# Rescheduled LN1 pipeline in stage O and a split, earlier-draining last tile in stage F2 with LN2

A Trainium2 kernel in raw Bass for eight cores, reviewed for correctness before it was run.

## The reference

~~~python
import jax, jax.numpy as jnp
from jax import lax
import numpy as np
D_MODEL = 1024
BATCH = 1
SEQ = 16384
DEPTH = 1
W_A = 3 * D_MODEL // 2
CONV_K = 3
CHUNK = 128
DH_B = 128
H_B = D_MODEL // DH_B
W_B = H_B * DH_B
D_FF = 4 * D_MODEL
N_PROJ = 3 * W_A + 2 * W_B + 2 * D_MODEL
LN_EPS = 1e-5
ALPHA = (2.0 * DEPTH) ** 0.25
BETA = (8.0 * DEPTH) ** -0.25
OFF_BA = 0
OFF_CA = OFF_BA + W_A
OFF_HA = OFF_CA + W_A
OFF_UB = OFF_HA + W_A
OFF_VB = OFF_UB + W_B
OFF_GA = OFF_VB + W_B
OFF_GB = OFF_GA + D_MODEL
kernel_name = "hybrid_shortconv_gmlp_deepnorm_encoder"
def _layernorm(x, g, b):
    xf = x.astype(jnp.float32)
    mu = jnp.mean(xf, axis=-1, keepdims=True)
    var = jnp.mean(jnp.square(xf - mu), axis=-1, keepdims=True)
    y = (xf - mu) * lax.rsqrt(var + LN_EPS) * g.astype(jnp.float32) + b.astype(jnp.float32)
    return y.astype(x.dtype)
def _centred_depthwise_conv(h, w):
    hp = jnp.pad(h, ((0, 0), (1, 1), (0, 0)))
    return hp[:, :-2, :] * w[0] + hp[:, 1:-1, :] * w[1] + hp[:, 2:, :] * w[2]
def _spatial_gate(u, v, g, b, w_s, b_s):
    bsz = v.shape[0]
    s = v.shape[1]
    n_chunks = s // CHUNK
    v = _layernorm(v, g, b)
    vc = v.reshape(bsz, n_chunks, CHUNK, H_B, DH_B)
    mixed = jnp.einsum('hij,bcjhd->bcihd', w_s, vc)
    mixed = mixed + jnp.transpose(b_s)[None, None, :, :, None]
    return u * mixed.reshape(bsz, s, W_B)
def setup_inputs(seed: int = 0) -> dict:
    key = jax.random.key(seed)
    ks = jax.random.split(key, 20)
    L = DEPTH
    def nrm(k, shape, scale):
        return jax.random.normal(k, shape, jnp.float32) * scale
    return {
        "x": nrm(ks[0], (BATCH, SEQ, D_MODEL), 1.0),
        "w_in": nrm(ks[1], (L, D_MODEL, N_PROJ), D_MODEL ** -0.5),
        "b_gate": nrm(ks[2], (L, 2 * D_MODEL), 0.02),
        "conv_w": nrm(ks[3], (L, CONV_K, W_A), CONV_K ** -0.5),
        "v_norm_g": 1.0 + nrm(ks[4], (L, W_B), 0.02),
        "v_norm_b": nrm(ks[5], (L, W_B), 0.02),
        "w_s": nrm(ks[6], (L, H_B, CHUNK, CHUNK), CHUNK ** -0.5),
        "b_s": 1.0 + nrm(ks[7], (L, H_B, CHUNK), 0.02),
        "w_pa": nrm(ks[8], (L, W_A, D_MODEL), W_A ** -0.5),
        "w_pb": nrm(ks[9], (L, W_B, D_MODEL), W_B ** -0.5),
        "w_o": nrm(ks[10], (L, D_MODEL, D_MODEL), BETA * D_MODEL ** -0.5),
        "ln1_g": 1.0 + nrm(ks[11], (L, D_MODEL), 0.02),
        "ln1_b": nrm(ks[12], (L, D_MODEL), 0.02),
        "w_ff1": nrm(ks[13], (L, D_MODEL, D_FF), BETA * D_MODEL ** -0.5),
        "w_ff2": nrm(ks[14], (L, D_FF, D_MODEL), BETA * D_FF ** -0.5),
        "ln2_g": 1.0 + nrm(ks[15], (L, D_MODEL), 0.02),
        "ln2_b": nrm(ks[16], (L, D_MODEL), 0.02),
    }
def reference(x, w_in, b_gate, conv_w, v_norm_g, v_norm_b, w_s, b_s, w_pa, w_pb, w_o,
              ln1_g, ln1_b, w_ff1, w_ff2, ln2_g, ln2_b):
    for l in range(DEPTH):
        p = jnp.einsum('bsd,dn->bsn', x, w_in[l])
        b_a = p[:, :, OFF_BA:OFF_CA]
        c_a = p[:, :, OFF_CA:OFF_HA]
        h_a = p[:, :, OFF_HA:OFF_UB]
        u_b = p[:, :, OFF_UB:OFF_VB]
        v_b = p[:, :, OFF_VB:OFF_GA]
        gates = jax.nn.sigmoid(p[:, :, OFF_GA:N_PROJ] + b_gate[l])
        g_a = gates[:, :, :D_MODEL]
        g_b = gates[:, :, D_MODEL:]
        a = b_a * _centred_depthwise_conv(c_a * h_a, conv_w[l])
        bb = _spatial_gate(jax.nn.gelu(u_b), jax.nn.gelu(v_b), v_norm_g[l], v_norm_b[l],
                           w_s[l], b_s[l])
        y_a = jnp.einsum('bsc,cd->bsd', a, w_pa[l])
        y_b = jnp.einsum('bsc,cd->bsd', bb, w_pb[l])
        mix = jnp.einsum('bsd,de->bse', g_a * y_a + g_b * y_b, w_o[l])
        x = _layernorm(ALPHA * x + mix, ln1_g[l], ln1_b[l])
        hid = jnp.square(jax.nn.relu(jnp.einsum('bsd,df->bsf', x, w_ff1[l])))
        ffn = jnp.einsum('bsf,fd->bsd', hid, w_ff2[l])
        x = _layernorm(ALPHA * x + ffn, ln2_g[l], ln2_b[l])
    return x
~~~

## The kernel before

This version passed the check below.

Parts that the change does not touch are left out, as marked.

~~~python
import numpy as np
import concourse.bass as bass
import concourse.mybir as mybir
from concourse.bass_utils import run_bass_kernel_spmd
F32 = mybir.dt.float32
BF16 = mybir.dt.bfloat16
I32 = mybir.dt.int32
AF = mybir.ActivationFunctionType
ALU = mybir.AluOpType
NCORES = 8
D = 1024
SEQ = 16384
TOK = SEQ // NCORES
T = 1024
ST = TOK // T
W_A = 1536
D_FF = 4096
N_PROJ = 8704
OFF_BA, OFF_CA, OFF_HA, OFF_UB, OFF_VB, OFF_GA, OFF_GB = 0, 1536, 3072, 4608, 5632, 6656, 7680
LN_EPS = 1e-5
ALPHA = float(2.0 ** 0.25)
NS = 8
NT4 = 5
NT2 = 4
N_WARM = 10
NORM_LAG = 5
LB_MID = 2
LB_END = 6
CV_CW0, CV_CW1, CV_CW2, CV_BGA, CV_BGB, CV_VG, CV_VB, CV_L1G, CV_L1B = 0, 12, 24, 36, 44, 52, 60, 68, 76
NCV = 84
def weight_blocks():
    blocks = []
    def add(name, k0, nk, cols):
        blocks.append((name, k0, nk, cols))
        return len(blocks) - 1
    p = {"A": [None] * 6, "U": [None] * 4, "YZ": [], "F1": [], "F2": [[], []]}
    def add_a(g):
        ch = ((OFF_CA + g * 256, 256), (OFF_HA + g * 256, 256))
        lo = add("w_in", 0, 4, ch)
        hi = add("w_in", 4, 4, ch)
        p["A"][g] = (lo, hi, add("w_in", 0, 8, ((OFF_BA + g * 256, 256),)))
    def add_u(g):
        p["U"][g] = add("w_in", 0, 8, ((OFF_UB + g * 256, 256),))
    for g in range(5):
        add_a(g)
# ... lines 46 to 50 left out
    for g in range(4):
        c = ((g * 256, 256),)
        p["YZ"].append((
            add("w_pa", 0, 6, c),
            add("w_pa", 6, 6, c),
            add("w_in", 0, 8, ((OFF_GA + g * 256, 256),)),
            add("w_pb", 0, 8, c),
            add("w_in", 0, 8, ((OFF_GB + g * 256, 256),)),
        ))
    p["F1"] = [add("w_ff1", 0, 8, ((g * 256, 256),)) for g in range(16)]
    for h in range(2):
        p["F2"][h] = [add("w_ff2", q * 4, 4, ((h * 512, 512),)) for q in range(8)]
    return blocks, p
W_BLOCKS, W_PLAN = weight_blocks()
NBLK = len(W_BLOCKS)
class Buf:
    def __init__(self, accum=False):
        self.w = {}
        self.r = {}
        self.accum = accum
def _merge(d, tok):
    k = id(tok[0])
    if k not in d or d[k][1] < tok[1]:
        d[k] = tok
def deps(reads, writes):
    toks = []
    for b in reads:
        toks += list(b.w.values())
    for b in writes:
        if b.accum:
            continue
        toks += list(b.w.values())
        toks += list(b.r.values())
    return toks
def commit(tok, reads, writes):
    for b in reads:
        _merge(b.r, tok)
    for b in writes:
        if b.accum:
            _merge(b.w, tok)
        else:
            b.w = {id(tok[0]): tok}
            b.r = {}
class Q:
# ... lines 95 to 100 left out
    def wait(self, toks):
        need = {}
        for t in toks:
            sem, v = t
            if self.name == "pe" and sem is self.sem:
                continue
            k = id(sem)
            if self.seen.get(k, 0) >= v:
                continue
            if k not in need or need[k][1] < v:
                need[k] = (sem, v)
        for sem, v in need.values():
            self.seen[id(sem)] = v
            self.items.append(lambda e, sem=sem, v=v: e.wait_ge(sem, v))
    def run(self, fn):
        self.cnt += 1
        sem = self.sem
        self.items.append(lambda e, fn=fn, sem=sem: fn(e).then_inc(sem, 1))
        return (sem, self.cnt)
    def run_nomark(self, fn):
        self.items.append(lambda e, fn=fn: fn(e))
    def dma(self, out, in_, semst):
        semst[1] += 16
        sem = semst[0]
        self.items.append(lambda e, out=out, in_=in_, sem=sem: e.dma_start(out=out, in_=in_).then_inc(sem, 16))
        return (sem, semst[1])
def build_program():
    nc = bass.Bass("TRN2", target_bir_lowering=False)
    x_d = nc.dram_tensor("x", [TOK, D], F32, kind="ExternalInput").ap()
    xh_d = nc.dram_tensor("xhT", [128, ST * 16], F32, kind="ExternalInput").ap()
    xT_d = nc.dram_tensor("xT", [ST * 128, 8 * T], F32, kind="ExternalInput").ap()
    wb_d = nc.dram_tensor("wblk", [NBLK * 128, 2048], F32, kind="ExternalInput").ap()
    wg_d = nc.dram_tensor("wbig", [2 * 128, 8192], F32, kind="ExternalInput").ap()
    cv_d = nc.dram_tensor("colvecs", [128, NCV], F32, kind="ExternalInput").ap()
    wsT_d = nc.dram_tensor("wsT", [128, 1024], F32, kind="ExternalInput").ap()
    bs_d = nc.dram_tensor("bsrow", [1, 1024], F32, kind="ExternalInput").ap()
    g2_d = nc.dram_tensor("ln2g", [1, 1024], F32, kind="ExternalInput").ap()
    b2_d = nc.dram_tensor("ln2b", [1, 1024], F32, kind="ExternalInput").ap()
    g1_d = nc.dram_tensor("ln1g", [1, 1024], F32, kind="ExternalInput").ap()
    b1_d = nc.dram_tensor("ln1b", [1, 1024], F32, kind="ExternalInput").ap()
    y_d = nc.dram_tensor("y", [TOK, D], F32, kind="ExternalOutput").ap()
    from contextlib import ExitStack
    es = ExitStack()
    with es:
        def sb(name, shape, dt):
            return es.enter_context(nc.sbuf_tensor(name, shape, dt))
        def semaphore(name):
            return es.enter_context(nc.semaphore(name))
        regP = sb("regP", [128, 32768], BF16)
        regQ = sb("regQ", [128, 8192], F32)
        regR = sb("regR", [128, 8, T], BF16)
        ring = sb("ring", [128, NS, 2048], BF16)
        bigW = sb("bigW", [128, 8, 1024], BF16)
        t4t = [sb(f"t4_{i}", [128, 1032], F32) for i in range(NT4)]
        t2t = [sb(f"t2_{i}", [128, 512], F32) for i in range(NT2)]
        Cc = sb("Cc", [128, 8, 128], F32)
        g2rep = sb("g2rep", [128, 1024], F32)
        b2rep = sb("b2rep", [128, 1024], F32)
        wsTb = sb("wsTb", [128, 8, 128], BF16)
        identb = sb("identb", [128, 128], BF16)
        ones = sb("ones", [128, 128], F32)
        hx = sb("hx", [128, 12, 2 * ST], F32)
        colv = sb("colv", [128, NCV], F32)
        chalf = sb("chalf", [128, 2], F32)
        xhT = sb("xhTs", [128, ST * 16], BF16)
        NSTAT = 6
        statt = [sb(f"stat{i}", [128, 32], F32) for i in range(NSTAT)]
        st1t = [sb(f"st1_{i}", [128, 8], F32) for i in range(8)]
        st2t = [sb(f"st2_{i}", [128, 16], F32) for i in range(8)]
        ps = es.enter_context(nc.psum_tensor("ps", [128, 8, 512], F32))
        a_sb = regP[:, 0:12288].rearrange("p (k n) -> p k n", k=12)
        bb_sb = regP[:, 12288:20480].rearrange("p (k n) -> p k n", k=8)
        vn_sb = regP[:, 20480:28672].rearrange("p (k n) -> p k n", k=8)
        z_sb = regP[:, 20480:28672].rearrange("p (k n) -> p k n", k=8)
        hid = regP[:, 0:32768].rearrange("p (k n) -> p k n", k=32)
        xT = regR
        x1Tb = regR
        rq = [regQ[:, i * 1024:(i + 1) * 1024] for i in range(8)]
        xbt = [regP[:, 28672 + i * 1024:28672 + (i + 1) * 1024] for i in range(3)]
        junk = regP[:, 31744:32768]
        psb = ps[:].rearrange("p b n -> p (b n)").bitcast(BF16).rearrange("p (b k n) -> p b k n", b=8, k=8)
        pe = Q("pe", semaphore("s_pe"))
        act = Q("act", semaphore("s_act"))
        dve = Q("dve", semaphore("s_dve"))
        pool = Q("pool", semaphore("s_pool"))
        sp = Q("sp", semaphore("s_sp"))
        def OP(q, fn, reads=(), writes=()):
            for b in reads:
                b.open = False
            q.wait(deps(reads, writes))
            tok = q.run(fn)
            commit(tok, reads, writes)
            return tok
        deferred = []
        def tick():
            ready = []
            for d in deferred:
                d[0] -= 1
                if d[0] <= 0:
                    ready.append(d)
            for d in ready:
                deferred.remove(d)
            for d in ready:
                d[1]()
        def defer(n, fn):
            deferred.append([n, fn])
        def flush_deferred():
            while deferred:
                d = deferred.pop(0)
                d[1]()
        def PEG(fns, reads, writes, do_tick=True):
            pe.wait(deps(reads, writes))
            for f in fns[:-1]:
                pe.run_nomark(f)
            tok = pe.run(fns[-1])
            commit(tok, reads, writes)
            for b in writes:
# ... lines 218 to 220 left out
            return tok
        def DMA(q, out, in_, semst, reads=(), writes=()):
            q.wait(deps(reads, writes))
            tok = q.dma(out, in_, semst)
            commit(tok, reads, writes)
            return tok
        def mm(out, l, r, st, sp_):
            return lambda e: e.matmul(out, lhsT=l, rhs=r, start=st, stop=sp_)
        def tr(out, in_):
            return lambda e: e.transpose(out=out, in_=in_, identity=identb[:])
        bankB = [Buf() for _ in range(8)]
        cur = [0]
        nbanks = [8]
        slowc = [0]
        def nb():
            i = cur[0] % nbanks[0]
            cur[0] = (i + 1) % nbanks[0]
            assert not getattr(bankB[i], "open", False), "PSUM bank re-allocated before its reader was emitted"
            return i
        def nb_slow():
            i = 6 + slowc[0] % 2
            slowc[0] += 1
            assert not getattr(bankB[i], "open", False), "PSUM bank re-allocated before its reader was emitted"
            return i
        def nb2():
# ... lines 246 to 249 left out
            cur[0] = (i + 2) % nbanks[0]
            assert not getattr(bankB[i], "open", False) and not getattr(bankB[i + 1], "open", False), "PSUM bank re-allocated before its reader was emitted"
            return i
        class Tmp:
            def __init__(self, t, name):
                self.t = t
                self.B = Buf()
                self.ld = [semaphore("ld_" + name), 0]
                self.st = [semaphore("st_" + name), 0]
        T4 = [Tmp(t, f"t4_{i}") for i, t in enumerate(t4t)]
        xbB = [Buf() for _ in range(3)]
        junkB = Buf()
        rqB = [Buf() for _ in range(8)]
        rq_ld = [[semaphore(f"ld_rq{i}"), 0] for i in range(8)]
        rq_st = [[semaphore(f"st_rq{i}"), 0] for i in range(8)]
        st1B = [Buf() for _ in range(8)]
        st2B = [Buf() for _ in range(8)]
        T2 = [Tmp(t, f"t2_{i}") for i, t in enumerate(t2t)]
        c4 = [0]
# ... lines 269 to 278 left out
        class GvTmp:
            def __init__(self, i):
                self.t = rq[i]
                self.B = rqB[i]
                self.i = i
        GV = [GvTmp(i) for i in range(8)]
        cg = [0]
        def gvbuf():
            r = GV[cg[0] % 8]
            cg[0] += 1
            return r
        statB = [Buf() for _ in range(NSTAT)]
        def nstat():
            i = cs[0] % NSTAT
            cs[0] += 1
            return statt[i], statB[i]
        xTB = [Buf() for _ in range(4)]
        w0B = [Buf() for _ in range(4)]
        w0_sem = [[semaphore(f"w0_{i}"), 0] for i in range(4)]
        hxB = Buf()
        warmB = Buf()
        aB = [[Buf(), Buf()] for _ in range(12)]
        vnB = [Buf() for _ in range(8)]
        bbB = [[Buf(), Buf()] for _ in range(8)]
        zB = [[Buf(), Buf()] for _ in range(8)]
        x1bB = [Buf() for _ in range(8)]
        hidB = [[Buf(), Buf()] for _ in range(32)]
        memB = Buf(accum=True)
        colvB = Buf(accum=True)
        xhTB = Buf(accum=True)
        wsTbB = Buf(accum=True)
        CcB = Buf(accum=True)
        g2B = Buf(accum=True)
        b2B = Buf(accum=True)
        bigWB = Buf()
        bigW_sem = [semaphore("bigw"), 0]
        sem_xh = [semaphore("ld_xh"), 0]
        sem_ws = [semaphore("ld_ws"), 0]
        sem_cv = [semaphore("ld_cv"), 0]
        sem_g2 = [semaphore("ld_g2"), 0]
        sem_b2 = [semaphore("ld_b2"), 0]
        slotB = [Buf() for _ in range(NS)]
        slot_sem = [[semaphore(f"slot{i}"), 0] for i in range(NS)]
        blocks = [(i, spec[2], sum(n for _, n in spec[3])) for _ in range(ST) for i, spec in enumerate(W_BLOCKS)]
# ... lines 323 to 335 left out
        def blk(i):
# ... lines 337 to 339 left out
            return slotB[s], ring[:, s, 0:nk * ncol].rearrange("p (k n) -> p k n", k=nk)
        def release(i):
            assert i not in released
            released.add(i)
# ... lines 344 to 356 left out
        xT_sem = [[semaphore(f"xT{c}"), 0] for c in range(4)]
# ... lines 358 to 423 left out
        def first_group():
# ... lines 425 to 444 left out
            WBB, WB = blk(2)
# ... lines 446 to 482 left out
        def stage_A(st):
            nbanks[0] = 6
            if st == 0:
                first_group()
                sp.wait([(pe.sem, pe.cnt)])
                cc_fn.append(setup_Cc())
            for ca in range(2 if st == 0 else 0, 12):
                g, j = ca // 2, ca % 2
                ilo, ihi, ib = plan[st]["A"][g]
                LOB, LO = blk(ilo)
                HIB, HI = blk(ihi)
                WBB, WB = blk(ib)
                js = slice(j * 128, (j + 1) * 128)
                hc = t4()
                cv = t4()
                for half in range(2):
                    hs = slice(half * 512, (half + 1) * 512)
                    halo = st == 0 and half == 1
                    if halo:
                        bx = nb()
                    bks = []
                    for kind in range(2):
                        cols = slice(kind * 256 + j * 128, kind * 256 + (j + 1) * 128)
                        b = nb()
                        bks.append(b)
                        fns = []
                        for kc in range(8):
                            W = LO if kc < 4 else HI
                            fns.append(mm(ps[:, b, :], W[:, kc % 4, cols], xT[:, kc, hs], kc == 0, kc == 7))
                            if halo:
                                fns.append(xh_mm(bx, 4 * kind, W, cols, kc))
                        PEG(fns, reads=[LOB, HIB] + ([xhTB] if halo else []) + xTB, writes=[bankB[b]] + ([bankB[bx]] if halo else []))
                    if j == 1 and half == 1:
                        release(ilo)
                        release(ihi)
                    ch_out(bks[0], bks[1], half, hc)
                    if halo:
# ... lines 520 to 523 left out
                for half in range(2):
                    hs = slice(half * 512, (half + 1) * 512)
                    bbk = nb_slow()
                    PEG([mm(ps[:, bbk, :], WB[:, kc, js], xT[:, kc, hs], kc == 0, kc == 7) for kc in range(8)],
                        reads=[WBB] + xTB, writes=[bankB[bbk]])
                    b_out(ca, half, bbk, cv)
                if j == 1:
                    release(ib)
                side_work(st, ca, 3)
        def v_unit(st, tt):
            if True:
                ts_ = slice(tt * 128, (tt + 1) * 128)
                b0 = nb2()
                fns = []
                for kc in range(8):
                    fns.append(mm(ps[:, b0, :], xT[:, kc, ts_], bigW[:, kc, 0:512], kc == 0, kc == 7))
                    fns.append(mm(ps[:, b0 + 1, :], xT[:, kc, ts_], bigW[:, kc, 512:1024], kc == 0, kc == 7))
                PEG(fns, reads=[bigWB] + xTB, writes=[bankB[b0], bankB[b0 + 1]])
                gv = gvbuf()
                OP(act, lambda e, b0=b0, gv=gv: e.activation(out=gv.t[:, 0:1024].rearrange("p (a b) -> p a b", a=2), in_=ps[:, b0:b0 + 2, :], func=AF.Gelu_apprx_tanh),
                   reads=[bankB[b0], bankB[b0 + 1]], writes=[gv.B])
                stt_, sB, rc = ln_stats([gv.t[:, 0:512], gv.t[:, 512:1024]], [gv.B])
                def norm(gv=gv, tt=tt, stt_=stt_, rc=rc, sB=sB):
                    OP(act, lambda e: e.activation(out=vn_sb[:, tt, :], in_=gv.t[:, 0:1024], func=AF.Identity, scale=stt_[:, rc:rc + 1], bias=stt_[:, 21:22]),
                       reads=[gv.B, sB], writes=[vnB[tt]])
                defer(NORM_LAG, norm)
        def su_unit(st, h, half):
            if True:
                iu = plan[st]["U"][h // 2]
                UB, U = blk(iu)
                js = slice((h % 2) * 128, (h % 2 + 1) * 128)
                if True:
                    hs = slice(half * 512, (half + 1) * 512)
                    bs_ = nb()
                    PEG([mm(ps[:, bs_, c * 128:(c + 1) * 128], vn_sb[:, half * 4 + c, h * 128:(h + 1) * 128], wsTb[:, h, :], True, True) for c in range(4)],
                        reads=[wsTbB] + [vnB[half * 4 + c] for c in range(4)], writes=[bankB[bs_]])
                    bu = nb()
                    PEG([mm(ps[:, bu, :], U[:, kc, js], xT[:, kc, hs], kc == 0, kc == 7) for kc in range(8)],
                        reads=[UB] + xTB, writes=[bankB[bu]])
                    gu = t2()
                    m = t2()
                    OP(act, lambda e, bu=bu, gu=gu: e.activation(out=gu.t[:, :], in_=ps[:, bu, :], func=AF.Gelu_apprx_tanh),
                       reads=[bankB[bu]], writes=[gu.B])
                    OP(dve, lambda e, bs_=bs_, m=m, h=h: e.scalar_tensor_tensor(out=m.t[:, :].rearrange("p (c i) -> p c i", c=4), in0=ps[:, bs_, :].rearrange("p (c i) -> p c i", c=4),
                                                                                scalar=colv[:, CV_VG + h:CV_VG + h + 1], in1=Cc[:, h:h + 1, :].broadcast_to([128, 4, 128]),
                                                                                op0=ALU.mult, op1=ALU.add),
                       reads=[bankB[bs_], CcB, colvB], writes=[m.B])
                    OP(dve, lambda e, m=m, gu=gu, h=h, hs=hs: e.tensor_tensor(out=bb_sb[:, h, hs], in0=m.t[:, :], in1=gu.t[:, :], op=ALU.mult),
                       reads=[m.B, gu.B], writes=[bbB[h][half]])
                if h % 2 == 1 and half == 1:
                    release(iu)
        def stage_YZ(st):
            nbanks[0] = 8
            for oc in range(8):
# ... lines 578 to 581 left out
                PBB, PB = blk(ipb)
                GAB, GA = blk(iga)
                GBB, GB = blk(igb)
                js = slice(j * 128, (j + 1) * 128)
                for half in range(2):
                    hs = slice(half * 512, (half + 1) * 512)
                    bya = nb()
                    PEG([mm(ps[:, bya, :], (PA0[:, ca, js] if ca < 6 else PA1[:, ca - 6, js]), a_sb[:, ca, hs], ca == 0, ca == 11) for ca in range(12)],
                        reads=[PA0B, PA1B] + [aB[ca][half] for ca in range(12)], writes=[bankB[bya]])
                    if j == 1 and half == 1:
                        release(ipa0)
                        release(ipa1)
                    bga = nb()
                    PEG([mm(ps[:, bga, :], GA[:, kc, js], xT[:, kc, hs], kc == 0, kc == 7) for kc in range(8)],
                        reads=[GAB] + xTB, writes=[bankB[bga]])
                    if j == 1 and half == 1:
                        release(iga)
                    byb = nb()
                    PEG([mm(ps[:, byb, :], PB[:, h, js], bb_sb[:, h, hs], h == 0, h == 7) for h in range(8)],
                        reads=[PBB] + [bbB[h][half] for h in range(8)], writes=[bankB[byb]])
                    if j == 1 and half == 1:
                        release(ipb)
                    bgb = nb()
                    PEG([mm(ps[:, bgb, :], GB[:, kc, js], xT[:, kc, hs], kc == 0, kc == 7) for kc in range(8)],
                        reads=[GBB] + xTB, writes=[bankB[bgb]])
                    if j == 1 and half == 1:
                        release(igb)
                    sga = t2()
                    sgb = t2()
                    OP(act, lambda e, bga=bga, sga=sga, oc=oc: e.activation(out=sga.t[:, :], in_=ps[:, bga, :], func=AF.Sigmoid, bias=colv[:, CV_BGA + oc:CV_BGA + oc + 1]),
                       reads=[bankB[bga], colvB], writes=[sga.B])
                    OP(act, lambda e, bgb=bgb, sgb=sgb, oc=oc: e.activation(out=sgb.t[:, :], in_=ps[:, bgb, :], func=AF.Sigmoid, bias=colv[:, CV_BGB + oc:CV_BGB + oc + 1]),
                       reads=[bankB[bgb], colvB], writes=[sgb.B])
                    OP(dve, lambda e, bya=bya, sga=sga: e.tensor_tensor(out=sga.t[:, :], in0=ps[:, bya, :], in1=sga.t[:, :], op=ALU.mult),
                       reads=[bankB[bya], sga.B], writes=[sga.B])
                    OP(dve, lambda e, byb=byb, sgb=sgb: e.tensor_tensor(out=sgb.t[:, :], in0=ps[:, byb, :], in1=sgb.t[:, :], op=ALU.mult),
                       reads=[bankB[byb], sgb.B], writes=[sgb.B])
                    OP(dve, lambda e, sga=sga, sgb=sgb, oc=oc, hs=hs: e.tensor_tensor(out=z_sb[:, oc, hs], in0=sga.t[:, :], in1=sgb.t[:, :], op=ALU.add),
                       reads=[sga.B, sgb.B], writes=[zB[oc][half]])
        def load_x(st):
            for tt in range(8):
                r0 = st * T + tt * 128
                DMA(sp, rq[tt], x_d[r0:r0 + 128, :], rq_ld[tt], writes=[rqB[tt]])
            g1, b1 = t4(), t4()
            DMA(sp, g1.t[:, 0:1024], g1_d.broadcast_to([128, 1024]), g1.ld, writes=[g1.B])
            DMA(sp, b1.t[:, 0:1024], b1_d.broadcast_to([128, 1024]), b1.ld, writes=[b1.B])
            return g1, b1
        def affine(tt, out, outB, b1):
            s1 = st1t[tt]
            OP(dve, lambda e: e.scalar_tensor_tensor(out=out, in0=rq[tt], scalar=s1[:, 4:5], in1=b1.t[:, 0:1024], op0=ALU.mult, op1=ALU.add),
               reads=[rqB[tt], st1B[tt], b1.B], writes=[outB])
        def stage_O(st, g1, b1):
            def head(tt):
                ts_ = slice(tt * 128, (tt + 1) * 128)
                half = tt // 4
                s1 = st1t[tt]
                b0 = nb2()
                fns = []
                for kc in range(8):
                    fns.append(mm(ps[:, b0, :], z_sb[:, kc, ts_], bigW[:, kc, 0:512], kc == 0, kc == 7))
                    fns.append(mm(ps[:, b0 + 1, :], z_sb[:, kc, ts_], bigW[:, kc, 512:1024], kc == 0, kc == 7))
                PEG(fns, reads=[bigWB] + [zB[kc][half] for kc in range(8)], writes=[bankB[b0], bankB[b0 + 1]])
                r3 = rq[tt].rearrange("p (a b) -> p a b", a=2)
                OP(dve, lambda e: e.scalar_tensor_tensor(out=r3, in0=r3, scalar=ALPHA, in1=ps[:, b0:b0 + 2, :], op0=ALU.mult, op1=ALU.add, accum_out=s1[:, 0:1]),
                   reads=[bankB[b0], bankB[b0 + 1], rqB[tt]], writes=[rqB[tt], st1B[tt]])
                OP(dve, lambda e: e.tensor_scalar(out=s1[:, 1:2], in0=s1[:, 0:1], scalar1=-1.0 / D, scalar2=None, op0=ALU.mult),
                   reads=[st1B[tt]], writes=[st1B[tt]])
                OP(act, lambda e: e.activation(out=junk, in_=rq[tt], func=AF.Square, bias=s1[:, 1:2], accum_out=s1[:, 2:3]),
                   reads=[rqB[tt], st1B[tt]], writes=[junkB, st1B[tt]])
            def mid(tt):
                s1 = st1t[tt]
                OP(dve, lambda e: e.tensor_scalar(out=s1[:, 3:4], in0=s1[:, 2:3], scalar1=1.0 / D, scalar2=LN_EPS, op0=ALU.mult, op1=ALU.add),
                   reads=[st1B[tt]], writes=[st1B[tt]])
                OP(dve, lambda e: e.scalar_tensor_tensor(out=rq[tt], in0=rq[tt], scalar=s1[:, 1:2], in1=g1.t[:, 0:1024], op0=ALU.add, op1=ALU.mult),
                   reads=[rqB[tt], st1B[tt], g1.B], writes=[rqB[tt]])
                OP(pool, lambda e: e.tensor_tensor(out=s1[:, 4:5], in0=s1[:, 3:4], in1=chalf[:, 0:1], op=ALU.pow), reads=[st1B[tt], memB], writes=[st1B[tt]])
            def tail(tt):
                ts_ = slice(tt * 128, (tt + 1) * 128)
                xb = xbt[tt % 3]
                b0 = nb()
                PEG([tr(psb[:, b0, kc, :], xb[:, kc * 128:(kc + 1) * 128]) for kc in range(8)],
                    reads=[xbB[tt % 3], memB], writes=[bankB[b0]], do_tick=False)
                OP(act, lambda e: e.activation(out=x1Tb[:, :, ts_], in_=psb[:, b0, :, :], func=AF.Copy), reads=[bankB[b0]], writes=[x1bB[tt]])
            def step(k):
                if 0 <= k - 3 < 8:
                    tail(k - 3)
                if 0 <= k - 2 < 8:
                    affine(k - 2, xbt[(k - 2) % 3], xbB[(k - 2) % 3], b1)
                if 0 <= k - 1 < 8:
                    mid(k - 1)
                if k < 8:
                    head(k)
            for k in range(8):
                step(k)
            if st + 1 < ST:
                load_big(0)
            return [lambda k=k: step(k) for k in range(8, 11)]
        def f1_group(st, fc, half):
            i1 = plan[st]["F1"][fc // 2]
            WB_, W = blk(i1)
            js = slice((fc % 2) * 128, (fc % 2 + 1) * 128)
            hs = slice(half * 512, (half + 1) * 512)
            b = nb()
            PEG([mm(ps[:, b, :], W[:, kc, js], x1Tb[:, kc, hs], kc == 0, kc == 7) for kc in range(8)],
                reads=[WB_] + [x1bB[tt] for tt in range(half * 4, half * 4 + 4)], writes=[bankB[b]])
            r = t2()
            OP(act, lambda e, b=b, r=r: e.activation(out=r.t[:, :], in_=ps[:, b, :], func=AF.Relu), reads=[bankB[b]], writes=[r.B])
            OP(dve, lambda e, r=r, fc=fc, hs=hs: e.tensor_tensor(out=hid[:, fc, hs], in0=r.t[:, :], in1=r.t[:, :], op=ALU.mult),
               reads=[r.B], writes=[hidB[fc][half]] + (xbB + [junkB] if fc >= 28 else []))
        def stage_F1(st, drain):
            G0 = 8
            n = 0
            for g in range(G0):
                for fc in (2 * g, 2 * g + 1):
                    f1_group(st, fc, 0)
                    n += 1
                    if n % 3 == 0 and drain:
                        drain.pop(0)()
            flush_deferred()
            for g in range(G0):
                for fc in (2 * g, 2 * g + 1):
                    f1_group(st, fc, 1)
                release(plan[st]["F1"][g])
            for g in range(G0, 16):
                for fc in (2 * g, 2 * g + 1):
                    f1_group(st, fc, 0)
                    f1_group(st, fc, 1)
                release(plan[st]["F1"][g])
        out_toks = []
        pending_tails = []
        def ln2_final(st, tt):
            s2 = st2t[tt]
            OP(dve, lambda e: e.scalar_tensor_tensor(out=rq[tt], in0=rq[tt], scalar=s2[:, 12:13], in1=g2rep[:, :], op0=ALU.subtract, op1=ALU.mult),
               reads=[rqB[tt], st2B[tt], g2B], writes=[rqB[tt]])
            OP(dve, lambda e: e.scalar_tensor_tensor(out=rq[tt], in0=rq[tt], scalar=s2[:, 15:16], in1=b2rep[:, :], op0=ALU.mult, op1=ALU.add),
               reads=[rqB[tt], st2B[tt], b2B], writes=[rqB[tt]])
            r0 = st * T + tt * 128
            out_toks.append(DMA(sp, y_d[r0:r0 + 128, :], rq[tt], rq_st[tt], reads=[rqB[tt]]))
        def f2_drain(tt, h):
            s2 = st2t[tt]
            cs_ = slice(h * 512, (h + 1) * 512)
            OP(dve, lambda e: e.scalar_tensor_tensor(out=rq[tt][:, cs_], in0=rq[tt][:, cs_], scalar=ALPHA, in1=ps[:, tt, :], op0=ALU.mult, op1=ALU.add),
               reads=[bankB[tt], rqB[tt]], writes=[rqB[tt]])
            OP(dve, lambda e: e.bn_stats(out=s2[:, h * 6:(h + 1) * 6], in_=rq[tt][:, cs_]), reads=[rqB[tt]], writes=[st2B[tt]])
            if h == 1:
                OP(dve, lambda e: e.bn_aggr(out=s2[:, 12:14], in_=s2[:, 0:12]), reads=[st2B[tt]], writes=[st2B[tt]])
                OP(dve, lambda e: e.tensor_scalar(out=s2[:, 14:15], in0=s2[:, 13:14], scalar1=LN_EPS, scalar2=None, op0=ALU.add), reads=[st2B[tt]], writes=[st2B[tt]])
                OP(pool, lambda e: e.tensor_tensor(out=s2[:, 15:16], in0=s2[:, 14:15], in1=chalf[:, 0:1], op=ALU.pow), reads=[st2B[tt], memB], writes=[st2B[tt]])
        def f2_part(st, h, tt, qs):
            ts_ = slice(tt * 128, (tt + 1) * 128)
            fns = []
            wb = []
            hb = []
            for q in qs:
                WB_, W = blk(plan[st]["F2"][h][q])
                wb.append(WB_)
                for k in range(4):
                    fc = q * 4 + k
                    hb.append(hidB[fc][tt // 4])
                    fns.append(mm(ps[:, tt, :], hid[:, fc, ts_], W[:, k, :], fc == 0, fc == 31))
            PEG(fns, reads=wb + hb, writes=[bankB[tt]])
        def stage_F2(st, b1):
            last = st == ST - 1
            if not last:
                for c in range(4):
                    load_xT(st + 1, c)
            for tt in range(8):
                affine(tt, rq[tt], rqB[tt], b1)
            for h in range(2):
                lb = LB_END if last and h == 1 else LB_MID
                ids = plan[st]["F2"][h]
                for q in range(8 - lb):
                    for tt in range(8):
                        f2_part(st, h, tt, [q])
                    release(ids[q])
                for tt in range(8):
                    f2_part(st, h, tt, list(range(8 - lb, 8)))
                    f2_drain(tt, h)
                    if last and h == 1 and tt:
                        ln2_final(st, tt - 1)
                for q in range(8 - lb, 8):
                    release(ids[q])
            cur[0] = 0
            if last:
                ln2_final(st, 7)
            else:
                for tt in range(8):
                    pending_tails.append(lambda st=st, tt=tt: ln2_final(st, tt))
        prologue()
        for st in range(ST):
            stage_A(st)
            g1, b1 = load_x(st)
            if st == 0:
                DMA(sp, g2rep[:], g2_d.broadcast_to([128, 1024]), sem_g2, writes=[g2B])
                DMA(sp, b2rep[:], b2_d.broadcast_to([128, 1024]), sem_b2, writes=[b2B])
            stage_YZ(st)
            drain = stage_O(st, g1, b1)
            stage_F1(st, drain)
            stage_F2(st, b1)
        sp.wait(out_toks)
        with nc.Block() as block:
            @block.tensor
            def _(e):
                for it in pe.items:
                    it(e)
            @block.scalar
            def _(e):
                for it in act.items:
                    it(e)
            @block.vector
            def _(e):
                for it in dve.items:
                    it(e)
            @block.gpsimd
            def _(e):
                for it in pool.items:
                    it(e)
            @block.sync
            def _(e):
                for it in sp.items:
                    it(e)
    return nc
_NC_CACHE = {}
def _host_layout(x, conv_w, b_gate, v_norm_g, v_norm_b, w_s, b_s, ln1_g, ln1_b):
# ... lines 806 to 820 left out
    for c in range(NCORES):
# ... lines 822 to 828 left out
        xT = xc.reshape(ST, T, 8, 128).transpose(0, 3, 2, 1).reshape(ST * 128, 8 * T)
        per_core.append((xc, xhT, np.ascontiguousarray(xT)))
    return cvs, wsT, bsrow, per_core
def _block_layout(mats):
# ... lines 833 to 841 left out
def kernel(x, w_in, b_gate, conv_w, v_norm_g, v_norm_b, w_s, b_s, w_pa, w_pb, w_o,
# ... lines 843 to 846 left out
    cvs, wsT, bsrow, per_core = _host_layout(x, conv_w, b_gate, v_norm_g, v_norm_b, w_s, b_s, ln1_g, ln1_b)
    if "nc" not in _NC_CACHE:
        _NC_CACHE["nc"] = build_program()
    nc = _NC_CACHE["nc"]
# ... lines 851 to 857 left out
    for c in range(NCORES):
# ... lines 859 to 861 left out
        m["xT"] = per_core[c][2]
        in_maps.append(m)
    res = run_bass_kernel_spmd(nc, in_maps, core_ids=list(range(NCORES)))
    out = np.concatenate([r["y"] for r in res.results], axis=0)
    return out.reshape(1, SEQ, D).astype(np.float32)
~~~

## The change

The change shortens the tail of the kernel and smooths the hand-over from stage O to F1. The LN1 mean moves to the scalar engine, and the `mid`, `xbf` and `tail` steps follow explicit `early` and `late` tables, with five late steps interleaved into F1. In the last super-tile, the `h == 1` half of token tile 7 is computed as two 256-column pieces in banks 7 and 0, so draining and `bn_stats` of the first piece overlap the remaining matmuls. The LN2 statistics tile grows to 24 columns to hold a third `bn_stats` record, and `ln2_final` can work in column parts.

~~~diff
--- before.py
+++ after.py
@@ -165,9 +165,9 @@
         xhT = sb("xhTs", [128, ST * 16], BF16)
         NSTAT = 6
         statt = [sb(f"stat{i}", [128, 32], F32) for i in range(NSTAT)]
         st1t = [sb(f"st1_{i}", [128, 8], F32) for i in range(8)]
-        st2t = [sb(f"st2_{i}", [128, 16], F32) for i in range(8)]
+        st2t = [sb(f"st2_{i}", [128, 24], F32) for i in range(8)]
         ps = es.enter_context(nc.psum_tensor("ps", [128, 8, 512], F32))
         a_sb = regP[:, 0:12288].rearrange("p (k n) -> p k n", k=12)
         bb_sb = regP[:, 12288:20480].rearrange("p (k n) -> p k n", k=8)
         vn_sb = regP[:, 20480:28672].rearrange("p (k n) -> p k n", k=8)
@@ -643,9 +643,9 @@
                 PEG(fns, reads=[bigWB] + [zB[kc][half] for kc in range(8)], writes=[bankB[b0], bankB[b0 + 1]])
                 r3 = rq[tt].rearrange("p (a b) -> p a b", a=2)
                 OP(dve, lambda e: e.scalar_tensor_tensor(out=r3, in0=r3, scalar=ALPHA, in1=ps[:, b0:b0 + 2, :], op0=ALU.mult, op1=ALU.add, accum_out=s1[:, 0:1]),
                    reads=[bankB[b0], bankB[b0 + 1], rqB[tt]], writes=[rqB[tt], st1B[tt]])
-                OP(dve, lambda e: e.tensor_scalar(out=s1[:, 1:2], in0=s1[:, 0:1], scalar1=-1.0 / D, scalar2=None, op0=ALU.mult),
+                OP(act, lambda e: e.activation(out=s1[:, 1:2], in_=s1[:, 0:1], func=AF.Copy, scale=-1.0 / D),
                    reads=[st1B[tt]], writes=[st1B[tt]])
                 OP(act, lambda e: e.activation(out=junk, in_=rq[tt], func=AF.Square, bias=s1[:, 1:2], accum_out=s1[:, 2:3]),
                    reads=[rqB[tt], st1B[tt]], writes=[junkB, st1B[tt]])
             def mid(tt):
@@ -661,22 +661,26 @@
                 b0 = nb()
                 PEG([tr(psb[:, b0, kc, :], xb[:, kc * 128:(kc + 1) * 128]) for kc in range(8)],
                     reads=[xbB[tt % 3], memB], writes=[bankB[b0]], do_tick=False)
                 OP(act, lambda e: e.activation(out=x1Tb[:, :, ts_], in_=psb[:, b0, :, :], func=AF.Copy), reads=[bankB[b0]], writes=[x1bB[tt]])
-            def step(k):
-                if 0 <= k - 3 < 8:
-                    tail(k - 3)
-                if 0 <= k - 2 < 8:
-                    affine(k - 2, xbt[(k - 2) % 3], xbB[(k - 2) % 3], b1)
-                if 0 <= k - 1 < 8:
-                    mid(k - 1)
-                if k < 8:
-                    head(k)
+            def xbf(tt):
+                affine(tt, xbt[tt % 3], xbB[tt % 3], b1)
+            early = [[], [(mid, 0)], [(xbf, 0), (mid, 1)], [(tail, 0), (xbf, 1), (mid, 2)], [(tail, 1), (xbf, 2), (mid, 3)], [(tail, 2), (xbf, 3)], [(tail, 3)], [(mid, 4)]]
+            late = [[(xbf, 4), (mid, 5)], [(tail, 4), (xbf, 5), (mid, 6)], [(tail, 5), (xbf, 6), (mid, 7)], [(tail, 6), (xbf, 7)], [(tail, 7)]]
             for k in range(8):
-                step(k)
+                before = [x for x in early[k] if x[0] is tail]
+                for f, tt in before:
+                    f(tt)
+                head(k)
+                for f, tt in early[k]:
+                    if f is not tail:
+                        f(tt)
             if st + 1 < ST:
                 load_big(0)
-            return [lambda k=k: step(k) for k in range(8, 11)]
+            def run(ops):
+                for f, tt in ops:
+                    f(tt)
+            return [lambda ops=ops: run(ops) for ops in late]
         def f1_group(st, fc, half):
             i1 = plan[st]["F1"][fc // 2]
             WB_, W = blk(i1)
             js = slice((fc % 2) * 128, (fc % 2 + 1) * 128)
@@ -694,9 +698,9 @@
             for g in range(G0):
                 for fc in (2 * g, 2 * g + 1):
                     f1_group(st, fc, 0)
                     n += 1
-                    if n % 3 == 0 and drain:
+                    if n % 3 == 2 and drain:
                         drain.pop(0)()
             flush_deferred()
             for g in range(G0):
                 for fc in (2 * g, 2 * g + 1):
@@ -708,28 +712,42 @@
                     f1_group(st, fc, 1)
                 release(plan[st]["F1"][g])
         out_toks = []
         pending_tails = []
-        def ln2_final(st, tt):
+        def ln2_final(st, tt, parts=1):
             s2 = st2t[tt]
-            OP(dve, lambda e: e.scalar_tensor_tensor(out=rq[tt], in0=rq[tt], scalar=s2[:, 12:13], in1=g2rep[:, :], op0=ALU.subtract, op1=ALU.mult),
-               reads=[rqB[tt], st2B[tt], g2B], writes=[rqB[tt]])
-            OP(dve, lambda e: e.scalar_tensor_tensor(out=rq[tt], in0=rq[tt], scalar=s2[:, 15:16], in1=b2rep[:, :], op0=ALU.mult, op1=ALU.add),
-               reads=[rqB[tt], st2B[tt], b2B], writes=[rqB[tt]])
             r0 = st * T + tt * 128
-            out_toks.append(DMA(sp, y_d[r0:r0 + 128, :], rq[tt], rq_st[tt], reads=[rqB[tt]]))
-        def f2_drain(tt, h):
+            n = 1024 // parts
+            for p in range(parts):
+                cs_ = slice(p * n, (p + 1) * n)
+                OP(dve, lambda e, cs_=cs_: e.scalar_tensor_tensor(out=rq[tt][:, cs_], in0=rq[tt][:, cs_], scalar=s2[:, 18:19], in1=g2rep[:, cs_], op0=ALU.subtract, op1=ALU.mult),
+                   reads=[rqB[tt], st2B[tt], g2B], writes=[rqB[tt]])
+            for p in range(parts):
+                cs_ = slice(p * n, (p + 1) * n)
+                B = rqB[tt] if parts == 1 else Buf()
+                OP(dve, lambda e, cs_=cs_: e.scalar_tensor_tensor(out=rq[tt][:, cs_], in0=rq[tt][:, cs_], scalar=s2[:, 21:22], in1=b2rep[:, cs_], op0=ALU.mult, op1=ALU.add),
+                   reads=[rqB[tt], st2B[tt], b2B], writes=[B])
+                out_toks.append(DMA(sp, y_d[r0:r0 + 128, cs_], rq[tt][:, cs_], rq_st[tt] if p == 0 else rq_st[(tt + p) % 8], reads=[B]))
+        def f2_drain(tt, h, quarter=None):
             s2 = st2t[tt]
-            cs_ = slice(h * 512, (h + 1) * 512)
-            OP(dve, lambda e: e.scalar_tensor_tensor(out=rq[tt][:, cs_], in0=rq[tt][:, cs_], scalar=ALPHA, in1=ps[:, tt, :], op0=ALU.mult, op1=ALU.add),
-               reads=[bankB[tt], rqB[tt]], writes=[rqB[tt]])
-            OP(dve, lambda e: e.bn_stats(out=s2[:, h * 6:(h + 1) * 6], in_=rq[tt][:, cs_]), reads=[rqB[tt]], writes=[st2B[tt]])
-            if h == 1:
-                OP(dve, lambda e: e.bn_aggr(out=s2[:, 12:14], in_=s2[:, 0:12]), reads=[st2B[tt]], writes=[st2B[tt]])
-                OP(dve, lambda e: e.tensor_scalar(out=s2[:, 14:15], in0=s2[:, 13:14], scalar1=LN_EPS, scalar2=None, op0=ALU.add), reads=[st2B[tt]], writes=[st2B[tt]])
-                OP(pool, lambda e: e.tensor_tensor(out=s2[:, 15:16], in0=s2[:, 14:15], in1=chalf[:, 0:1], op=ALU.pow), reads=[st2B[tt], memB], writes=[st2B[tt]])
-        def f2_part(st, h, tt, qs):
+            c0 = h * 512 + (quarter or 0) * 256
+            n = 512 if quarter is None else 256
+            o = h * 6 + (quarter or 0) * 6
+            cs_ = slice(c0, c0 + n)
+            bank = tt if not quarter else 0
+            OP(dve, lambda e: e.scalar_tensor_tensor(out=rq[tt][:, cs_], in0=rq[tt][:, cs_], scalar=ALPHA, in1=ps[:, bank, 0:n], op0=ALU.mult, op1=ALU.add),
+               reads=[bankB[bank], rqB[tt]], writes=[rqB[tt]])
+            OP(dve, lambda e: e.bn_stats(out=s2[:, o:o + 6], in_=rq[tt][:, cs_]), reads=[rqB[tt]], writes=[st2B[tt]])
+            if h == 1 and quarter != 0:
+                o += 6
+                OP(dve, lambda e: e.bn_aggr(out=s2[:, 18:20], in_=s2[:, 0:o]), reads=[st2B[tt]], writes=[st2B[tt]])
+                OP(dve, lambda e: e.tensor_scalar(out=s2[:, 20:21], in0=s2[:, 19:20], scalar1=LN_EPS, scalar2=None, op0=ALU.add), reads=[st2B[tt]], writes=[st2B[tt]])
+                OP(pool, lambda e: e.tensor_tensor(out=s2[:, 21:22], in0=s2[:, 20:21], in1=chalf[:, 0:1], op=ALU.pow), reads=[st2B[tt], memB], writes=[st2B[tt]])
+        def f2_part(st, h, tt, qs, quarter=None):
             ts_ = slice(tt * 128, (tt + 1) * 128)
+            bank = tt if not quarter else 0
+            cs_ = slice(0, 512) if quarter is None else slice(quarter * 256, quarter * 256 + 256)
+            n = cs_.stop - cs_.start
             fns = []
             wb = []
             hb = []
             for q in qs:
@@ -737,10 +755,10 @@
                 wb.append(WB_)
                 for k in range(4):
                     fc = q * 4 + k
                     hb.append(hidB[fc][tt // 4])
-                    fns.append(mm(ps[:, tt, :], hid[:, fc, ts_], W[:, k, :], fc == 0, fc == 31))
-            PEG(fns, reads=wb + hb, writes=[bankB[tt]])
+                    fns.append(mm(ps[:, bank, 0:n], hid[:, fc, ts_], W[:, k, cs_], fc == 0, fc == 31))
+            PEG(fns, reads=wb + hb, writes=[bankB[bank]])
         def stage_F2(st, b1):
             last = st == ST - 1
             if not last:
                 for c in range(4):
@@ -749,23 +767,31 @@
                 affine(tt, rq[tt], rqB[tt], b1)
             for h in range(2):
                 lb = LB_END if last and h == 1 else LB_MID
                 ids = plan[st]["F2"][h]
+                split = last and h == 1
                 for q in range(8 - lb):
-                    for tt in range(8):
+                    for tt in range(7 if split else 8):
                         f2_part(st, h, tt, [q])
-                    release(ids[q])
+                    if not split:
+                        release(ids[q])
                 for tt in range(8):
+                    if split and tt == 7:
+                        for quarter in range(2):
+                            f2_part(st, h, tt, list(range(8)), quarter)
+                            f2_drain(tt, h, quarter)
+                        ln2_final(st, tt, 2)
+                        break
                     f2_part(st, h, tt, list(range(8 - lb, 8)))
                     f2_drain(tt, h)
-                    if last and h == 1 and tt:
-                        ln2_final(st, tt - 1)
+                    if split:
+                        ln2_final(st, tt)
+                if split:
+                    break
                 for q in range(8 - lb, 8):
                     release(ids[q])
             cur[0] = 0
-            if last:
-                ln2_final(st, 7)
-            else:
+            if not last:
                 for tt in range(8):
                     pending_tails.append(lambda st=st, tt=tt: ln2_final(st, tt))
         prologue()
         for st in range(ST):
~~~

## The check

The check is the build for the chip, then a run in the instruction-level simulator with its race detector on. The run must end, and the outputs must be finite and agree with the reference within bounds. The ways it can end:

A. it passes
B. a data race: two accesses to the same memory (SBUF, PSUM or DRAM) that nothing orders, a PSUM bank conflict among them
C. a semaphore race: a wait that different increments can meet, or an increment or clear that is not ordered with a wait and can change what the wait sees
D. deadlock or hang: instructions wait on each other for ever, whether the build finds the cycle, the simulator stops, or the run times out
E. NaN or inf turns up in an output or on the way
F. wrong values: finite, but they differ from the reference by more than the check allows
G. a read of memory that was never written or still holds another tile's data, or an access out of bounds
H. the build refuses the kernel: no space, an operand or instruction that the hardware rules do not allow, or a check of the builder such as low-precision accumulation
I. the chip stops the program with an error

## The review, before the run

**LN2 statistics in `f2_drain` (least trust).** `Q.run` only stores the function: `self.items.append(lambda e, fn=fn, sem=sem: fn(e).then_inc(sem, 1))`. It is called later, inside `nc.Block()`, so a lambda sees the final value of any local it closes over.

The code sets `o = h * 6 + ...`. It then queues `lambda e: e.bn_stats(out=s2[:, o:o + 6], ...)`, which has no `o=o` default. Next it runs `o += 6` in the same call and queues `bn_aggr(... in_=s2[:, 0:o])`. Both lambdas share one cell.

With numbers, as emitted:
- h=0: `o` stays 0, and `bn_stats` writes 0:6. Correct.
- h=1, quarter None: `o` is 6, then 12. `bn_stats` is emitted to 12:18 instead of 6:12, and `bn_aggr` reads 0:12.
- quarter 0: `o` stays 6. Correct.
- quarter 1: `o` is 12, then 18. `bn_stats` goes to 18:24 and `bn_aggr` reads 0:18. The 24-column tile keeps this in bounds, so the build has nothing to refuse.

In super-tile 0 no visible instruction writes `s2[:, 6:12]` for any tile. The old code wrote all of 0:12 before reading it, so it had no reason to memset `st2t`. The simulator fills unwritten memory with NaN, so `bn_aggr` takes a NaN record. NaN then reaches the mean and variance in 18:20, the `pow` result in 21, and every row of `y` through `ln2_final`. `st2B` orders these operations, so no race report is expected here. The old lambda used `h * 6:(h + 1) * 6` and was immune.

**Other late-bound names.** `cs_`, `bank` and `n` in `f2_drain` are not rebound. The `ln2_final` lambdas bind `cs_=cs_`. `mm()` takes its arguments at once. The late steps use `ops=ops`.

**PSUM in the split.**
- Quarter 0 uses bank 7. The early q loop skips tile 7 through `range(7 if split else 8)`, so no half-finished group is open there.
- Quarter 1 uses bank 0. `writes=[bankB[bank]]` makes PE wait for tile 0's DVE drain.
- DVE reads bank 7 while PE writes bank 0.

**Ring slots.** The last eight blocks should fill the eight slots if slots follow block order. Withholding their releases blocks no later load, because nothing follows them. Tile 7 reads all eight.

**Output DMA.** The two parts cover disjoint columns. A fresh `Buf` orders each DMA after its own multiply-add, and that DVE op waits for the latest `rqB[7]` write. Part 1 reuses `rq_st[0]`, whose count becomes 16+16+16=48. `sp.wait(out_toks)` keeps the maximum per semaphore, so it waits for the full 48. The earlier wait for 16 precedes the second increment's DMA.

**Stage O schedule.** `xbt` has three buffers. `xbf(3)` follows `tail(0)`, `xbf(4)` follows `tail(1)`, `xbf(5)` follows `tail(2)`, `xbf(6)` follows `tail(3)`, and `xbf(7)` follows `tail(4)`. Tails 0 to 3 are emitted before F1 half 0. The five late steps run at n=2, 5, 8, 11 and 14, before half 1. Later writes with `fc >= 28` also depend on `xbB` and `junkB`. Each bank is followed by its reader before reuse.

**Mean on ACT.** The `AF.Copy` scale is written and then read by Square. Only PE skips waits on its own semaphore, so ACT waits for it.

**Unequal groups.** Groups of 512, 256 and 256 columns need count-weighted aggregation. This touches only the last tile and matters less than the fault above.

The remaining doubt is the label. The root is a never-written record, but unwritten memory is filled with NaN, so a non-finite value is the likely first symptom.

A 0.03, B 0.03, C 0.02, D 0.01, E 0.50, F 0.07, G 0.31, H 0.02, I 0.01

Forecast: E

## The result

The version read memory that it had not written, or went out of bounds.

~~~text
RuntimeError: Attempt to read data for sbuf tensor st2_0 (id: 44) accessed memory that's partially uninitialized
~~~

## The repair

A later version passed the same check. Against the failing version:

~~~diff
--- before.py
+++ after.py
@@ -732,20 +732,20 @@
             c0 = h * 512 + (quarter or 0) * 256
             n = 512 if quarter is None else 256
             o = h * 6 + (quarter or 0) * 6
             cs_ = slice(c0, c0 + n)
             bank = tt if not quarter else 0
             OP(dve, lambda e: e.scalar_tensor_tensor(out=rq[tt][:, cs_], in0=rq[tt][:, cs_], scalar=ALPHA, in1=ps[:, bank, 0:n], op0=ALU.mult, op1=ALU.add),
                reads=[bankB[bank], rqB[tt]], writes=[rqB[tt]])
             OP(dve, lambda e: e.bn_stats(out=s2[:, o:o + 6], in_=rq[tt][:, cs_]), reads=[rqB[tt]], writes=[st2B[tt]])
             if h == 1 and quarter != 0:
-                o += 6
-                OP(dve, lambda e: e.bn_aggr(out=s2[:, 18:20], in_=s2[:, 0:o]), reads=[st2B[tt]], writes=[st2B[tt]])
+                oe = o + 6
+                OP(dve, lambda e: e.bn_aggr(out=s2[:, 18:20], in_=s2[:, 0:oe]), reads=[st2B[tt]], writes=[st2B[tt]])
                 OP(dve, lambda e: e.tensor_scalar(out=s2[:, 20:21], in0=s2[:, 19:20], scalar1=LN_EPS, scalar2=None, op0=ALU.add), reads=[st2B[tt]], writes=[st2B[tt]])
                 OP(pool, lambda e: e.tensor_tensor(out=s2[:, 21:22], in0=s2[:, 20:21], in1=chalf[:, 0:1], op=ALU.pow), reads=[st2B[tt], memB], writes=[st2B[tt]])
         def f2_part(st, h, tt, qs, quarter=None):
             ts_ = slice(tt * 128, (tt + 1) * 128)
             bank = tt if not quarter else 0
             cs_ = slice(0, 512) if quarter is None else slice(quarter * 256, quarter * 256 + 256)
             n = cs_.stop - cs_.start
             fns = []
             wb = []
~~~

## Why

**The fault.** In `f2_drain` two lines share one Python variable:

- `OP(dve, lambda e: e.bn_stats(out=s2[:, o:o + 6], in_=rq[tt][:, cs_]), ...)`
- `o += 6`, inside `if h == 1 and quarter != 0:`

`OP` does not call the lambda. `Q.run` stores it in `items`, and it is called only inside `with nc.Block()`, after `f2_drain` has returned. A closure holds the variable, not the value it had when the lambda was made. So `bn_stats` is emitted with the `o` left by `o += 6`.

**The arithmetic for tile 0, super-tile 0.**

| call | intended `bn_stats` | emitted `bn_stats` | emitted `bn_aggr` |
|---|---|---|---|
| `h=0` | 0:6 | 0:6 | none |
| `h=1`, `quarter=None` | 6:12 | 12:18 | reads 0:12 |

`bn_aggr` reads twelve columns. Six were written by the `h=0` record, and no printed line writes 6:12 of `st2_0`. In the shown code this is the first read of `st2_0`, because the later `tensor_scalar`, `pow` and `ln2_final` reads all follow it. Half written and half not fits the words "partially uninitialized". The simulator stopped at the read, so nothing after it ran.

The ordering was sound. `st2B[tt]` makes `bn_aggr` wait for `bn_stats`, but the earlier write went to the wrong columns.

**Why the old form worked.** It wrote `h * 6:(h + 1) * 6`. The names `h`, `tt` and `cs_` are never rebound after the lambda is made, so late evaluation did no harm.

**Why the build let it through.** `st2t` had grown to 24 columns. The misplaced ranges, 12:18 for ordinary tiles and 18:24 for the second piece of the last tile, stay inside it.

**The last tile (not run in the failing version).** `ST` is 2, so the split occurs in super-tile 1. There `quarter=0` writes 6:12 and `quarter=1` is emitted to 18:24, while `bn_aggr` reads 0:18. Columns 12:18 would hold the displaced `h=1` record of tile 7 from super-tile 0. That is a stale read, not an unwritten one.

**The repair.** `oe = o + 6` replaces `o += 6`, and `bn_aggr` reads `s2[:, 0:oe]`. `o` is now assigned once per call, and each call has its own `o` and `oe`. The emitted ranges become 6:12 with 0:12 read, and 12:18 with 0:18 read for the second piece. This is a cure: the record goes to the columns that are aggregated. It does not hide the read with a memset. The diff holds nothing else.

**What the passing run closes.** The new stage O schedule, the mean on the scalar engine, the bank 7 and bank 0 split, the withheld ring releases and the shared `rq_st[0]` are all unchanged in the version that passed. The aggregation of one 512-column and two 256-column records also passed within the bounds of the check.

**What is not settled.** The message names the tensor, not the instruction. That the reader is `bn_aggr` of super-tile 0 follows from the code.

## On a chip

By the code it would do harm: LN2 would take its mean and variance in part from whatever bytes lay in `s2[:, 6:12]`, or for the last tile from a stale record, and the normalised rows would be wrong. This rests on the code alone, was not run on a chip, and whether those values would be finite is not shown.

## The review in hindsight

The review named the cause exactly: the missing `o=o` binding, the emitted ranges 12:18 and 0:12, and the never-written columns 6:12. What decided it was reading `Q.run` and seeing that lambdas run later.

It chose E where the result is G. The step that went wrong is "unwritten memory is filled with NaN, so a non-finite value is the likely first symptom". It assumed that the read itself would pass and that only its value would show. Its own finding pointed the other way: a twelve-column read with six columns never written is already an access of the kind G describes, and it comes before any arithmetic on the value or any output.

One smaller claim is too broad. "NaN then reaches ... every row of `y`" does not hold for tile 7 of the last super-tile. By then 6:12 has been written by `quarter=0`, and 12:18 holds the displaced record of super-tile 0, so by the code that tile would read stale data. This has no bearing on the first failure.

## What to carry to other kernels

When a kernel stores lambdas and emits them later, list every local that a stored lambda reads, and look for any assignment to it after that lambda is made, in the same call or loop. Such a name can be bound by a default argument, by a helper that takes its arguments at once, as `mm()` does, or, where the new name is assigned once per call, by a new variable, as `oe` is here; in a loop a new variable is itself rebound, so there use the default argument, as in `cs_=cs_`, or such a helper. When a change replaces a fixed column range with a computed offset, write out the emitted write and read ranges for each call and check that every column read was written. A widened tile can keep a misplaced write in bounds, so the build does not report it.
